# A change to a kernel

A Trainium2 kernel in Tile. Each change is traced through the code before it is run; then its result is given, and at the end why.

## The inputs

From the reference program:

~~~python
D_MODEL = 2048
BATCH = 1
SEQ = 256
DEPTH = 1
N_META = 16
BLOCK_Q = 128
D_MIX = D_MODEL
D_ATTN = D_MIX // 2
D_CONV = D_MIX - D_ATTN
ATTN_HEAD_DIM = 128
N_ATTN_HEADS = D_ATTN // ATTN_HEAD_DIM
CONV_GROUP_DIM = 128
N_CONV_GROUPS = D_CONV // CONV_GROUP_DIM
GROUP_DIM = 128
N_GROUPS = D_MIX // GROUP_DIM
CONV_WIDTH = 3
D_FF = -(-8 * D_MODEL // (3 * 256)) * 256
D_IN = 3 * D_ATTN + 3 * D_CONV + N_ATTN_HEADS
EPS = 1e-6
NEG = -1e30
GRID_W = 64
CTX_LEN = 256
MLA_HEADS = 8
MLA_NOPE = 128
MLA_ROPE = 64
MLA_V = 128
MLA_Q_RANK = 512
MLA_KV_RANK = 512
MLA_SCALE = (MLA_NOPE + MLA_ROPE) ** -0.5
ROPE_BASE = 10000.0
NA_HEADS = 4
NA_HEAD_DIM = 128
NA_KH = 8
NA_KW = 16
NA_SCALE = NA_HEAD_DIM ** -0.5
FN_GROUPS = 4
FN_CH = 128
MLA_WIDTH = MLA_HEADS * MLA_V
NA_WIDTH = NA_HEADS * NA_HEAD_DIM
FN_WIDTH = FN_GROUPS * FN_CH
MIX_WIDTH = MLA_WIDTH + NA_WIDTH + FN_WIDTH
IN_SPLITS = (MLA_Q_RANK, MLA_KV_RANK, MLA_ROPE, NA_WIDTH, NA_WIDTH, NA_WIDTH, FN_WIDTH)
def setup_inputs(seed=0):
    out = dict(first_inputs(seed))
    for name, value in second_inputs(seed + 1).items():
        if name != "x":
            out[name + "_2"] = value
    return out
def setup_inputs(seed=0):
    import zlib
    import numpy as np
    out = dict(_drawn_inputs(seed))
    spreads = {}
    factors = {'out_gain': 3.505,
     'norm_ffn': 4.808,
     'final_norm': 2.731,
     'g_attn_2': 8.0,
     'g_ffn_2': 4.315,
     'g_q_2': 8.0,
     'g_kv_2': 8.0,
     'na_rpb_2': 8.0,
     'conv_b_2': 4.97,
     'g_final_2': 2.781}
    for name, (base, spread) in spreads.items():
        noise = np.random.default_rng([zlib.crc32(name.encode()), seed]).standard_normal(out[name].shape)
        drawn = base * np.exp(spread * noise) if base else spread * noise
        out[name] = __import__('jax').numpy.asarray(drawn.astype(out[name].dtype))
    for name, factor in factors.items():
        out[name] = (out[name] * factor).astype(out[name].dtype)
    return out
~~~

## The kernel

This version passes the check below. Parts that the changes do not touch are left out, as marked.

~~~python
from contextlib import ExitStack
import numpy as np
import concourse.bacc as bacc
import concourse.bass as bass
import concourse.tile as tile
from concourse import mybir
from concourse.bass_utils import run_bass_kernel_spmd
F32 = mybir.dt.float32
F32R = mybir.dt.float32r
AF = mybir.ActivationFunctionType
ALU = mybir.AluOpType
AX = mybir.AxisListType
P = 128
D = 2048
KT = 16
S = 256
NM = 16
TX = S + NM
FF = 44
EPS = 1e-6
NEG = -1e30
NAS = 128 ** -0.5
MLAS = 192 ** -0.5
THIRDS = [(0, 16), (16, 30), (30, 44)]
LN_EXP = "natural_log_exp_and_others"
U = 8
BUFS = {
    "m0": 1, "m1": 1, "m2": 1, "m3": 1, "m4": 1, "m5": 1, "n4": 3, "s2a": 2, "s2b": 2, "s1a": 2, "s1b": 2,
    "s1c": 3, "gr": 2, "gv": 1, "gt": 1, "kr": 1, "nm": 2, "ll": 2, "mx": 2, "ca": 1, "cb": 1, "cc": 1,
}
PHASES = {"w1": 130, "w2": 264, "w3": 122, "w4": 264}
COLS = {}
def _cols():
    o = 0
    for name, n in (
        ("norm_mix", 16), ("out_gain", 16), ("norm_ffn", 16), ("final_norm", 16), ("g_attn", 16),
        ("g_ffn", 16), ("g_final", 16), ("g_q", 4), ("g_kv", 4), ("conv_w", 24), ("conv_w_2", 264),
        ("conv_b_2", 88), ("b_mod", 96), ("b_f", 1),
    ):
        COLS[name] = o
        o += n
    return o
NCOLS = _cols()
class Meter:
    def __init__(self, engine, cost):
        self.engine, self.cost, self.t = engine, cost, 0.0
    def __getattr__(self, name):
        f = getattr(self.engine, name)
        def call(*args, **kw):
            self.t += self.cost(name, args, kw)
            return f(*args, **kw)
        return call
def _free(ap):
    n = 1
    for x in ap.shape[1:]:
        n *= x
    return n
def _dve_cost(name, args, kw):
    out = args[0] if args else kw["out"]
    if name == "memset":
        return 0.0
    n = _free(args[1]) if name == "tensor_reduce" else _free(out)
    return 65 + n / (1.92 if name == "tensor_scalar" else 0.96)
def _pe_cost(name, args, kw):
    rhs = kw.get("rhs", args[1] if len(args) > 1 else None)
    n = _free(rhs)
    if name == "transpose":
        return 110.0
    if rhs.dtype == F32R:
        return 213.0 if n < 256 else 2 + n / 2.4
    return 8 + 4 * n / 2.4
class Stream:
    RAW = 4
    BUFS = 4
    LOOK = 3
    def __init__(self, nc, vector, ctx, tc, drams, hook):
        self.nc, self.vector = nc, vector
        self.drams = [(n, c) for n, cnt in PHASES.items() for c in range(cnt)]
        self.dr = drams
        self.raw_pool = ctx.enter_context(tc.tile_pool(name="wraw", bufs=self.RAW))
        self.w_pool = ctx.enter_context(tc.tile_pool(name="wsplit", bufs=self.BUFS))
        self.hook = hook
        self.order = {n: [] for n in PHASES}
        self.pos = 0
        self.loaded = 0
        self.prepped = 0
        self.raw = {}
        self.units = {}
    def load(self, n):
        while self.loaded < min(n, len(self.drams)):
            name, c = self.drams[self.loaded]
            t = self.raw_pool.tile([P, U, P], F32, tag="raw", name="raw")
            self.nc.sync.dma_start(out=t, in_=self.dr[name][c])
            self.raw[self.loaded] = t
            self.loaded += 1
    def prep(self, u):
        while self.prepped <= min(u, len(self.drams) - 1):
# ... lines 98 to 100 left out
            wh = self.w_pool.tile([P, U, P], F32R, tag="wh", name="wh")
            wl = self.w_pool.tile([P, U, P], F32R, tag="wl", name="wl")
            self.nc.scalar.copy(wh, src)
            self.vector.tensor_tensor(wl, src, wh.bitcast(F32), op=ALU.subtract)
            self.units[v] = (wh, wl)
            self.units.pop(v - self.BUFS, None)
# ... lines 107 to 109 left out
    def take(self, key, look=None):
        u, i = divmod(self.pos, U)
        self.order[self.drams[u][0]].append(key)
        self.prep(u + (self.LOOK if look is None else look))
        self.pos += 1
        wh, wl = self.units[u]
        return wh, wl, i
    def pad(self):
        while self.pos % U:
            self.order[self.drams[self.pos // U][0]].append(None)
            self.pos += 1
def body(tc, d, ctx):
    nc = tc.nc
    V, A, T, G = Meter(nc.vector, _dve_cost), nc.scalar, Meter(nc.tensor, _pe_cost), nc.gpsimd
    const = ctx.enter_context(tc.tile_pool(name="const", bufs=1))
    big = ctx.enter_context(tc.tile_pool(name="big", bufs=1))
    scr = ctx.enter_context(tc.tile_pool(name="scr", bufs=1))
    pp = ctx.enter_context(tc.tile_pool(name="pp", bufs=3, space=bass.MemoryType.PSUM))
    ps2 = ctx.enter_context(tc.tile_pool(name="ps2", bufs=2, space=bass.MemoryType.PSUM))
    ps1 = ctx.enter_context(tc.tile_pool(name="ps1", bufs=1, space=bass.MemoryType.PSUM))
    tasks = []
    def tick():
        for g in list(tasks):
            try:
                next(g)
            except StopIteration:
                tasks.remove(g)
    def go(g):
        if next(g, tasks) is not tasks:
            tasks.append(g)
    def drain_until(act, k):
        while k not in act.done:
            tick()
    def drain():
        while tasks:
            tick()
    def pj():
        return pp.tile([P, 512], F32, tag="pj", name="pj")
    def st(shape, tag, dt=F32):
        return scr.tile(shape, dt, tag=tag, name=tag, bufs=BUFS[tag])
    MODW = 1024
    mod = {"i": 0, "ld": 0, "on": False, "ln": True}
    mod_list = [("A", kh, ct) for kh in range(2) for ct in range(32)]
    mod_list += [("B", kh, ct) for kh in range(2) for ct in range(32, 96)]
    mod_raw = {}
    mod_bc = {}
    modx = const.tile([P, 2, 96], F32, name="modx")
    modc = const.tile([P, 2, 32], F32, name="modc")
    def mod_load_one():
        sec, kh, ct = mod_list[mod["ld"]]
        if (sec, kh) not in mod_bc:
            mod_bc.clear()
            t = st([P, MODW], "m3")
            G.dma_start(out=t, in_=d["c_bc"][kh])
            tt = None
            if sec == "A":
                tt = st([P, MODW], "m4")
                G.dma_start(out=tt, in_=d["cc_bc"][kh])
            mod_bc[sec, kh] = (t, tt)
        t = st([P, MODW], "m%d" % (mod["ld"] % 3))
        G.dma_start(out=t, in_=d["w_mod"][kh, ct])
        mod_raw[mod["ld"]] = t
        mod["ld"] += 1
    def mod_load():
        i = mod["i"]
        while mod["ld"] < min(i + 3, len(mod_list)) and mod_list[mod["ld"]][:2] == mod_list[i][:2]:
            mod_load_one()
    def mod_gen():
        while mod["i"] < len(mod_list):
            i = mod["i"]
            sec, kh, ct = mod_list[i]
            mod_load()
            t, tt = mod_bc[sec, kh]
            if i == 0 or mod_list[i - 1][:2] != (sec, kh):
                yield
                yield
                A.activation(t, t, AF.Silu)
                if tt is not None:
                    A.activation(tt, tt, AF.Silu)
                if mod["ln"]:
                    A.preload_act_table_set(LN_EXP)
                yield
            raw = mod_raw.pop(i)
            if sec == "A":
                junk = st([P, MODW], "m5", mybir.dt.bfloat16)
                V.tensor_tensor_reduce(junk, raw, tt, 1.0, 0.0, ALU.mult, ALU.add, modc[:, kh, ct:ct + 1])
                yield
            V.tensor_tensor_reduce(raw, raw, t, 1.0, 0.0, ALU.mult, ALU.add, modx[:, kh, ct:ct + 1])
            mod["i"] += 1
            if mod["i"] < len(mod_list):
                mod_load()
            yield
    mod["gen"] = mod_gen()
    def mod_one():
        next(mod["gen"], None)
    def hook():
        tick()
        V.t = max(V.t, T.t - 3000)
        if mod["on"] and mod["i"] < len(mod_list):
            while V.t + 1000 < T.t and mod["i"] < len(mod_list):
                t = V.t
                mod_one()
                if V.t == t:
                    break
    ws = Stream(nc, V, ctx, tc, d, hook)
    cols = const.tile([P, NCOLS], F32, name="cols")
    A.preload_act_table_set(LN_EXP)
    nc.sync.dma_start(out=cols, in_=d["cols"])
    resid = const.tile([P, KT, TX], F32, name="resid")
    xr = resid[:, :, NM:TX]
    for g in range(4):
        nc.sync.dma_start(out=resid[:, 4 * g:4 * g + 4, :], in_=d["xT"][:, 4 * g:4 * g + 4, :])
        ws.load(g + 1)
    ident = const.tile([P, P], F32, name="ident")
    nc.sync.dma_start(out=ident, in_=d["ident"])
    ones = const.tile([P, P], F32, name="ones")
    V.memset(ones, 1.0)
    def col(name, i, n=1):
        o = COLS[name] + i
        return cols[:, o:o + n]
    class Act:
        def __init__(self, parts):
            self.t = []
            self.done = set()
            for tl, n in parts:
                self.t += [(tl, i) for i in range(n)]
        def h(self, k, a=None, b=None):
            tl, i = self.t[k]
            return tl[:, i, 0, a:b]
        def l(self, k, a=None, b=None):
            tl, i = self.t[k]
            return tl[:, i, 1, a:b]
    def slots_a(n):
        return Act([
            (big.tile([P, 8, 2, n], F32R, tag="A1", name="A1"), 8),
            (big.tile([P, 4, 2, n], F32R, tag="A2a", name="A2a"), 4),
            (big.tile([P, 4, 2, n], F32R, tag="A2b", name="A2b"), 4),
        ])
    def slots_b(n):
        return Act([
            (big.tile([P, 8, 2, n], F32R, tag="B1", name="B1"), 8),
            (big.tile([P, 8, 2, n], F32R, tag="B2", name="B2"), 8),
        ])
    def split_from(act, k, src):
        h = act.h(k)
        A.copy(h, src)
        V.tensor_tensor(act.l(k), src, h.bitcast(F32), op=ALU.subtract)
        act.done.add(k)
    def mm3(out, tk, act, k, a, b, start, stop):
        wh, wl, i = tk
        assert k in act.done
        T.matmul(out, lhsT=wh[:, i, :], rhs=act.h(k, a, b), start=start, stop=False)
        T.matmul(out, lhsT=wh[:, i, :], rhs=act.l(k, a, b), start=False, stop=False)
        T.matmul(out, lhsT=wl[:, i, :], rhs=act.h(k, a, b), start=False, stop=stop)
    def proj(keys, act, ks, a, b, mid=None):
        pss = [pj() for _ in keys]
        for n, k in enumerate(ks):
            for (w, c), ps in zip(keys, pss):
                mm3(ps[:, :b - a], ws.take((w, k, c)), act, k, a, b, n == 0, n == len(ks) - 1)
            if mid is not None:
                mid(n)
        return pss
    def proj_nat(w, act, nk, toks, c0, look=None, taken=None):
        pss = [pj() for _ in toks]
        for k in range(nk):
            if taken is None:
                tk = [ws.take((w, k, c0 + c)) for c in range(4)]
            else:
                tk = taken[k]
            wh, wl, i = tk[0]
            assert i % 4 == 0
            for t, ps in zip(toks, pss):
                xh, xl = act.h(k, P * t, P * t + P), act.l(k, P * t, P * t + P)
                T.matmul(ps, lhsT=xh, rhs=wh[:, i:i + 4, :], start=k == 0, stop=False)
                T.matmul(ps, lhsT=xh, rhs=wl[:, i:i + 4, :], start=False, stop=False)
                T.matmul(ps, lhsT=xl, rhs=wh[:, i:i + 4, :], start=False, stop=k == nk - 1)
        return pss
    def po(shape=(P, 512)):
        return ps1.tile(list(shape), F32, tag="po", name="po")
    def rsqrt(v, out):
        t = st([P, v.shape[-1]], "gt")
        A.activation(out, v, AF.Ln)
        A.activation(out, out, AF.Exp, scale=-0.5)
        A.activation(t, out, AF.Square)
        V.scalar_tensor_tensor(out=t, in0=t, scalar=-0.5, in1=v, op0=ALU.mult, op1=ALU.mult)
        V.scalar_tensor_tensor(out=out, in0=t, scalar=1.5, in1=out, op0=ALU.add, op1=ALU.mult)
    def rstd_of(ps, n, out):
        v = st([P, out.shape[-1]], "gv")
        V.tensor_scalar(v, ps, 1.0 / n, EPS, op0=ALU.mult, op1=ALU.add)
        rsqrt(v, out)
    h1 = slots_b(TX)
    acc = const.tile([P, 512], F32, name="acc")
    accs = st([P, TX], "s2b")
    def x_prep(k):
        g = col("norm_mix", k)
        h = h1.h(k)
        A.activation(h, resid[:, k, :], AF.Copy, scale=g)
        V.scalar_tensor_tensor(
            out=h1.l(k), in0=resid[:, k, :], scalar=g, in1=h.bitcast(F32), op0=ALU.mult, op1=ALU.subtract
        )
        h1.done.add(k)
        x = resid[:, k, :]
        if k == 0:
# ... lines 313 to 325 left out
    def x_stat():
        ps = po()
        T.matmul(ps[:, :TX], lhsT=ones, rhs=accs, start=True, stop=False)
        T.matmul(ps[:, :TX], lhsT=ones, rhs=acc[:, :TX], start=False, stop=True)
        rstd_of(ps[:, :TX], D, rstd)
        A.activation(rstd_sq, rstd, AF.Square)
# ... lines 332 to 337 left out
    mask0, mask1 = masks[:, 0:144], masks[:, 144:]
    sel = st([8, 8 * P], "ca")
    nc.sync.dma_start(out=sel, in_=d["sel"])
    csums = st([8, 2, 256 + TX], "cb")
    csum = [csums[:, 0, :], csums[:, 1, :]]
    V.memset(csums[:, :, 0:256], 0.0)
    y1 = slots_a(S)
    ALLK = list(range(KT))
    cs_box = {}
    def f_evac(ps):
        ft = st([8, 3, TX], "n4")
        fw = st([8, 2, TX], "n4")
        z, t, s = (ft[:, i, :] for i in range(3))
        w, q = fw[:, 0, :], fw[:, 1, :]
        V.tensor_tensor(z, ps[0:8, :TX], rstd[0:8, :], op=ALU.mult)
        V.tensor_scalar(z, z, col("b_f", 0)[0:8], None, op0=ALU.add)
        yield
        A.activation(t, z, AF.Abs)
        A.activation(t, t, AF.Tanh, scale=0.5)
        A.preload_act_table_set(LN_EXP)
        yield
        V.tensor_scalar(s, t, 3.0, None, op0=ALU.add)
        V.reciprocal(s, s)
        V.tensor_scalar(t, t, -1.0, 1.0, op0=ALU.mult, op1=ALU.add)
        V.tensor_tensor(s, s, t, op=ALU.mult)
        V.tensor_tensor(w, s, s, op=ALU.mult)
        V.tensor_scalar(q, w, 1.0 / 17.0, None, op0=ALU.mult)
        for i in range(7, 0, -1):
            V.scalar_tensor_tensor(out=q, in0=q, scalar=1.0 / (2 * i + 1), in1=w, op0=ALU.add, op1=ALU.mult)
        yield
        V.scalar_tensor_tensor(out=q, in0=q, scalar=1.0, in1=s, op0=ALU.add, op1=ALU.mult)
        V.tensor_scalar(z, z, 0.0, None, op0=ALU.min)
        V.scalar_tensor_tensor(
            out=csum[0][:, 256:], in0=q, scalar=-2.0, in1=z, op0=ALU.mult, op1=ALU.add
        )
        step, cur = 1, 0
        while step < TX:
            a, b = csum[cur], csum[1 - cur]
            V.tensor_tensor(b[:, 256:], a[:, 256:], a[:, 256 - step:256 + TX - step], op=ALU.add)
            step *= 2
            cur = 1 - cur
            if step == 16:
                yield
        cs_box["t"] = csum[cur]
    def gnorm(z, sq, j):
        yield
        yield
        ps = po()
        T.matmul(ps[:, :S], lhsT=ones, rhs=sq, start=True, stop=True)
        r = st([P, S], "gr")
        rstd_of(ps[:, :S], P, r)
        yield
        V.scalar_tensor_tensor(out=z, in0=z, scalar=col("out_gain", j), in1=r, op0=ALU.mult, op1=ALU.mult)
        split_from(y1, j, z)
    def attn1(h, q, hd):
        while "t" not in cs_box:
            yield
        yield
        cs = cs_box["t"]
        k, vt = hd[:, 0:TX], hd[:, TX:2 * TX]
        sc = []
        for i, n in ((0, 144), (1, TX)):
            ps = ps2.tile([P, 512], F32, tag="S", name="S")
            T.matmul(ps[:, :n], lhsT=q[:, P * i:P * i + P], rhs=k[:, :n], start=True, stop=False)
            T.matmul(ps[:, :n], lhsT=sel[:, P * h:P * h + P], rhs=cs[:, 256:256 + n], start=False, stop=True)
            sc.append(ps)
        tv = po()
        T.transpose(tv[:, 0:128], vt[:, 16:144], ident)
        T.transpose(tv[:, 128:256], vt[:, 144:272], ident)
        T.transpose(tv[0:16, 256:384], vt[:, 0:16], ident)
        vn = st([P, 384], "s2a")
        prob = []
        nm = st([P, 2], "nm")
        l = st([P, 2], "ll")
        for i, n in ((0, 144), (1, TX)):
            p = hd[:, 3 * TX:3 * TX + n] if i == 0 else hd[:, 2 * TX:3 * TX]
            V.tensor_tensor_reduce(
                p, sc[i][:, :n], mask0 if i == 0 else mask1, -1.0, -NEG * 10, ALU.add, ALU.min, nm[:, i:i + 1]
            )
            prob.append(p)
        A.copy(vn[:, 0:256], tv[:, 0:256])
        A.copy(vn[0:16, 256:384], tv[0:16, 256:384])
        for i, n in ((0, 144), (1, TX)):
            A.activation(
                prob[i], prob[i], AF.Exp, bias=nm[:, i:i + 1], scale=-1.0, accum_out=l[:, i:i + 1]
            )
        V.reciprocal(l, l)
        for i, n in ((0, 144), (1, TX)):
            V.tensor_scalar(prob[i], prob[i], l[:, i:i + 1], None, op0=ALU.mult)
        yield
        yield
        t0 = ps2.tile([P, 512], F32, tag="T", name="T0")
        t1 = ps2.tile([P, 512], F32, tag="T", name="T1")
        T.transpose(t0[:, 0:128], prob[0][:, 16:144], ident)
        T.transpose(t0[:, 128:256], prob[1][:, 16:144], ident)
        T.transpose(t0[:, 256:384], prob[1][:, 144:272], ident)
        T.transpose(t1[0:16, 0:128], prob[0][:, 0:16], ident)
        T.transpose(t1[0:16, 128:256], prob[1][:, 0:16], ident)
        ptm = st([P, 512 + 128], "s2b")
        pt, pm = ptm[:, 0:384], ptm[0:16, 384:640]
        A.copy(pt, t0[:, :384])
        V.tensor_copy(pm, t1[0:16, :256])
        yield
        ps = po()
        T.matmul(ps[:, :S], lhsT=vn[:, 0:128], rhs=pt[:, 0:256], start=True, stop=False)
        T.matmul(ps[:, :S], lhsT=vn[0:16, 256:384], rhs=pm, start=False, stop=False)
        T.matmul(ps[:, 128:256], lhsT=vn[:, 128:256], rhs=pt[:, 256:384], start=False, stop=True)
        o = st([P, S], "s1b")
        sq = st([P, S], "s1c")
        A.copy(o, ps[:, :S])
        A.activation(sq, ps[:, :S], AF.Square)
        yield from gnorm(o, sq, h)
    def q_evac(ps):
        q = st([P, S], "s1a")
        V.scalar_tensor_tensor(out=q, in0=ps[:, :S], scalar=NAS, in1=rstd[:, NM:], op0=ALU.mult, op1=ALU.mult)
        return q
    def kv_evac(ps, t):
        V.tensor_tensor(t, ps[:, :TX], rstd, op=ALU.mult)
    def head_tile():
        return st([P, 4 * TX], "n4")
    def first_group():
        pss = [pj() for _ in range(3)]
        keys = [("w_in_f", 0), ("w_in", 0), ("w_in", 8)]
        rng = [(0, TX), (NM, TX), (0, TX)]
        for k in ALLK:
            for (w, c), (a, b), ps in zip(keys, rng, pss):
                mm3(ps[:, :b - a], ws.take((w, k, c)), h1, k, a, b, k == 0, k == KT - 1)
            if k == 13:
                x_stat()
        return pss
    pf, pq, pk = first_group()
    q = q_evac(pq)
    hd = head_tile()
    kv_evac(pk, hd[:, 0:TX])
    go(f_evac(pf))
    mod["on"] = True
    for h in range(8):
        if h > 0:
            q = q_evac(proj([("w_in", h)], h1, ALLK, NM, TX)[0])
            hd = head_tile()
            kv_evac(proj([("w_in", 8 + h)], h1, ALLK, 0, TX)[0], hd[:, 0:TX])
        kv_evac(proj([("w_in", 16 + h)], h1, ALLK, 0, TX)[0], hd[:, TX:2 * TX])
        go(attn1(h, q, hd))
    def conv_mix(ps, gc, u, y, box, j):
        V.tensor_tensor(u, ps[:, :258], gc, op=ALU.mult)
        V.tensor_tensor(u, u, rstd_sq[:, 14:TX], op=ALU.mult)
        yield
        A.activation(y, u[:, 2:258], AF.Copy, scale=col("conv_w", 16 + j))
        yield
        V.scalar_tensor_tensor(out=y, in0=u[:, 1:257], scalar=col("conv_w", 8 + j), in1=y, op0=ALU.mult, op1=ALU.add)
        V.scalar_tensor_tensor(out=y, in0=u[:, 0:256], scalar=col("conv_w", j), in1=y, op0=ALU.mult, op1=ALU.add)
        V.tensor_tensor(y, y, rstd[:, NM:], op=ALU.mult)
        box.append(y)
    def conv_out(ps, box, j):
        while not box:
            yield
        y = box[0]
        z = st([P, S], "s1b")
        sq = st([P, S], "s1c")
        V.tensor_tensor(z, ps[:, :S], y, op=ALU.mult)
        yield
        A.activation(sq, z, AF.Square)
        yield from gnorm(z, sq, 8 + j)
    for j in range(8):
        ps = proj([("w_in", 32 + j)], h1, ALLK, 14, TX)[0]
        cv = st([P, 3, TX], "n4")
        gc, u, y = cv[:, 0, :258], cv[:, 1, :258], cv[:, 2, :S]
        A.copy(gc, ps[:, :258])
        box = []
        go(conv_mix(proj([("w_in", 40 + j)], h1, ALLK, 14, TX)[0], gc, u, y, box, j))
        go(conv_out(proj([("w_in", 24 + j)], h1, ALLK, NM, TX)[0], box, j))
    ws.pad()
    hf = slots_b(S)
    def acc_add(sq, first):
        if first:
            V.tensor_copy(acc[:, :S], sq)
        else:
            V.tensor_tensor(acc[:, :S], acc[:, :S], sq, op=ALU.add)
    def out1_evac(ps, j):
        V.tensor_tensor(xr[:, j, :], xr[:, j, :], ps[:, :S], op=ALU.add)
        yield
        g = col("norm_ffn", j)
        h = hf.h(j)
        sq = st([P, S], "s1c")
        A.activation(h, xr[:, j, :], AF.Copy, scale=g)
        A.activation(sq, xr[:, j, :], AF.Square)
        yield
        V.scalar_tensor_tensor(
            out=hf.l(j), in0=xr[:, j, :], scalar=g, in1=h.bitcast(F32), op0=ALU.mult, op1=ALU.subtract
        )
        hf.done.add(j)
        acc_add(sq, j == 0)
    def groups_first(n, first):
        yield list(range(first))
        for j in range(first, n):
            yield [j]
    for js in groups_first(KT, 3):
        mid = (lambda n: drain() if n == 14 else None) if len(js) > 1 else None
        pss = proj([("w_out", j) for j in js], y1, ALLK, 0, S, mid)
        for j, ps in zip(js, pss):
            go(out1_evac(ps, j))
    ws.pad()
    rf = st([P, S], "kr")
    def ffn1_stat():
        ps = po()
        T.matmul(ps[:, :S], lhsT=ones, rhs=acc[:, :S], start=True, stop=True)
        rstd_of(ps[:, :S], D, rf)
    def g_evac(ps, g):
        t = g["t"] = st([P, S], "s1b")
        V.tensor_tensor(t, ps[:, :S], rf, op=ALU.mult)
        yield
        A.activation(t, t, AF.Silu)
        yield
        V.tensor_tensor(t, t, rf, op=ALU.mult)
        g["done"] = True
    def u_evac(ps, g, act, i):
        while "done" not in g:
            yield
        g = g["t"]
        V.tensor_tensor(g, ps[:, :S], g, op=ALU.mult)
        yield
        h = act.h(i)
        A.copy(h, g)
        yield
        V.tensor_tensor(act.l(i), g, h.bitcast(F32), op=ALU.subtract)
        act.done.add(i)
    mod["ln"] = False
    act = slots_a(S)
    acc2 = acc
    def down1_evac(ps, j, last):
        V.tensor_tensor(xr[:, j, :], xr[:, j, :], ps[:, :S], op=ALU.add)
        if last:
            yield
            sq = st([P, 512], "s2a")
            A.activation(sq[:, 0:S], xr[:, j, :], AF.Square)
            A.activation(sq[:, S:], xr[:, j, :], AF.Square, scale=col("final_norm", j))
            yield
            if j == 0:
                V.tensor_copy(acc2, sq)
            else:
                V.tensor_tensor(acc2, acc2, sq, op=ALU.add)
    ctx_state = {}
    def mod_finish_a():
        for t, n in ((modx, 96), (modc, 32)):
            V.tensor_tensor(t[:, 0, 0:32], t[:, 0, 0:32], t[:, 1, 0:32], op=ALU.add)
            V.tensor_tensor(t[:, 0, 0:32], t[:, 0, 0:32], col("b_mod", 0, 32), op=ALU.add)
            V.scalar_tensor_tensor(
                out=t[:, 1, 0:16], in0=t[:, 0, 16:32], scalar=1.0, in1=col("g_attn", 0, 16),
                op0=ALU.add, op1=ALU.mult,
            )
    def mod_finish_b():
        V.tensor_tensor(modx[:, 0, 32:96], modx[:, 0, 32:96], modx[:, 1, 32:96], op=ALU.add)
        V.tensor_tensor(modx[:, 0, 32:96], modx[:, 0, 32:96], col("b_mod", 32, 64), op=ALU.add)
        V.scalar_tensor_tensor(
            out=modx[:, 1, 64:80], in0=modx[:, 0, 64:80], scalar=1.0, in1=col("g_ffn", 0, 16),
            op0=ALU.add, op1=ALU.mult,
        )
    def norm_group(src, r, gt, go_, sht, sho, dst, g):
        t = st([P, 4, S], "n4")
        rb = r.unsqueeze(1).to_broadcast([P, 4, S])
        V.tensor_tensor(t, src, rb, op=ALU.mult)
        yield
        for i in range(4):
            k = 4 * g + i
            A.activation(
                t[:, i, :], t[:, i, :], AF.Identity,
                scale=gt[:, go_ + k:go_ + k + 1], bias=sht[:, sho + k:sho + k + 1],
            )
            A.copy(dst.h(k), t[:, i, :])
        yield
        for i in range(4):
            k = 4 * g + i
            V.tensor_tensor(dst.l(k), t[:, i, :], dst.h(k).bitcast(F32), op=ALU.subtract)
            dst.done.add(k)
    def ctx_prep():
        mod_finish_a()
        ca = st([P, 4, S], "n4")
        for g in range(4):
            t = st([P, 4, S], "n4") if g else ca
            G.dma_start(out=t, in_=d["ctxT"][:, 4 * g:4 * g + 4, :])
            A.activation(t, t, AF.Square)
            if g:
                V.tensor_tensor(ca, ca, t, op=ALU.add)
            yield
        V.tensor_tensor(ca[:, 0:2, :], ca[:, 0:2, :], ca[:, 2:4, :], op=ALU.add)
        V.tensor_tensor(ca[:, 0, :], ca[:, 0, :], ca[:, 1, :], op=ALU.add)
        yield
        ps = po()
        T.matmul(ps[:, :S], lhsT=ones, rhs=ca[:, 0, :], start=True, stop=True)
        rc = st([P, S], "gr")
        rstd_of(ps[:, :S], D, rc)
        yield
        ch = slots_b(S)
        ctx_state["h"] = ch
        for g in range(4):
            t = st([P, 4, S], "n4")
            G.dma_start(out=t, in_=d["ctxT"][:, 4 * g:4 * g + 4, :])
            yield
            yield from norm_group(t, rc, modc[:, 1, :], 0, modc[:, 0, :], 0, ch, g)
    first = True
    for ti, (f0, f1) in enumerate(THIRDS):
        act.done.clear()
        lst = [(w, f) for f in range(f0, f1) for w in ("w_gate", "w_up")]
        g = None
        i = 0
        while i < len(lst):
            n = 3 if first else 1
            mid = (lambda n: ffn1_stat() if n == 8 else None) if first else None
            first = False
            keys = lst[i:i + n]
            pss = proj(keys, hf, ALLK, 0, S, mid)
            for (w, f), ps in zip(keys, pss):
                if w == "w_gate":
                    g = {}
                    go(g_evac(ps, g))
                else:
                    go(u_evac(ps, g, act, f - f0))
            i += n
        last = ti == 2
        if last:
            while mod["i"] < len(mod_list):
                mod_one()
            A.preload_act_table_set(LN_EXP)
            go(ctx_prep())
        for j in range(KT):
            ps = pj()
            for k in range(f0, f1):
                if k == f1 - 1 and j == 0:
                    drain_until(act, k - f0)
                mm3(ps[:, :S], ws.take(("w_down", k, j)), act, k - f0, 0, S, k == f0, k == f1 - 1)
            go(down1_evac(ps, j, last))
    ws.pad()
    mod_finish_b()
    xh = slots_a(S)
    def x2_norm():
        for _ in range(4):
            yield
        ps = po()
        T.matmul(ps, lhsT=ones, rhs=acc2, start=True, stop=True)
        r1 = st([P, S], "gr")
        r2 = st([P, S], "gr")
        v2 = st([P, S], "s1a")
        V.tensor_copy(v2, ps[:, S:])
        rstd_of(ps[:, :S], D, r1)
        yield
        t = st([P, S], "s1a")
        V.tensor_tensor(t, r1, r1, op=ALU.mult)
        V.tensor_tensor(t, t, v2, op=ALU.mult)
        rstd_of(t, D, r2)
        yield
        for g in range(4):
            for i in range(4):
                k = 4 * g + i
                V.scalar_tensor_tensor(
                    out=xr[:, k, :], in0=xr[:, k, :], scalar=col("final_norm", k), in1=r1,
                    op0=ALU.mult, op1=ALU.mult,
                )
            yield
            yield from norm_group(xr[:, 4 * g:4 * g + 4, :], r2, modx[:, 1, :], 0, modx[:, 0, :], 0, xh, g)
            yield
    kns = [st([P, 2, 512], "m%d" % i) for i in range(2)]
    vns = [st([P, 2, 512], "m%d" % i) for i in (2, 3)]
    kr = st([P, 512], "kr")
    ckvc = st([P, 4, S], "m4")
    def kn(h):
        return kns[h // 2][:, h % 2, :]
    def vn(t):
        return vns[t // 2][:, t % 2, :]
# ... lines 706 to 708 left out
    cb = st([P, 4, S], "cb")
# ... lines 710 to 712 left out
    cc = st([P, 3 * P], "cc")
# ... lines 714 to 725 left out
        ps = po()
# ... lines 727 to 735 left out
        ps = proj([("kn", c)], ch, ALLK, 0, S)[0]
        A.copy(kn(c)[:, S:], ps[:, :S])
    for c in range(4):
        ps = proj([("ckv", c)], ch, ALLK, 0, S)[0]
        A.copy(ckvc[:, c, :], ps[:, :S])
    ps = proj([("kr", 0)], ch, ALLK, 0, S)[0]
    A.copy(kr[:, S:], ps[:, :S])
    for t, ps in enumerate(proj_nat("vn", ch, KT, (0, 1), 0)):
        A.copy(vn(2 + t), ps)
    go(lat_norm(ckvc, "g_kv"))
    mla_in = big.tile([P, 16, S], F32, tag="B1", name="mla_in")
    qn, fx, cq, ckv = (mla_in[:, 4 * i:4 * i + 4, :] for i in range(4))
    y2b = big.tile([P, 8, 2, S], F32R, tag="B2", name="y2b")
    def y2_split(tl, i, src):
        h = tl[:, i, 0, :]
        A.copy(h, src)
        V.tensor_tensor(tl[:, i, 1, :], src, h.bitcast(F32), op=ALU.subtract)
    def softmax_tail(prob, l):
        V.reciprocal(l, l)
        for i in range(2):
            V.tensor_scalar(prob[i], prob[i], l[:, i:i + 1], None, op0=ALU.mult)
    def pv(prob, vsl, tl, i, gap=2):
        pts = []
        for half in range(2):
            tp = ps2.tile([P, 512], F32, tag="T", name="T0")
# ... lines 761 to 772 left out
        for _ in range(gap):
            yield
        ps = po()
# ... lines 776 to 781 left out
    def na_head(h):
# ... lines 783 to 786 left out
        nm = st([P, 2], "nm")
        l = st([P, 2], "ll")
        prob = []
        for qi in range(2):
            ps = ps2.tile([P, 512], F32, tag="S", name="S")
# ... lines 792 to 800 left out
    def fourier(g):
        x = fx[:, g, :]
        ps = ps2.tile([P, 512], F32, tag="S", name="S")
# ... lines 804 to 808 left out
        ps = pj()
# ... lines 810 to 819 left out
        ps = ps2.tile([P, 512], F32, tag="T", name="T0")
        T.matmul(ps[:, :S], lhsT=wfn[:, g, :], rhs=sp, start=True, stop=True)
        y2_split(y2b, 4 + g, ps[:, :S])
    def seq(*gens):
        for g in gens:
            yield from g
            yield
    for c in range(4):
        ps = proj([("qn", c)], xh, ALLK, 0, S)[0]
        A.activation(qn[:, c, :], ps[:, :S], AF.Copy, scale=NAS)
    for c in range(4):
        ps = proj([("kn", c)], xh, ALLK, 0, S)[0]
        A.copy(kn(c)[:, :S], ps[:, :S])
    for t, ps in enumerate(proj_nat("vn", xh, KT, (0, 1), 0)):
# ... lines 834 to 836 left out
        ps = proj([("ckv", c)], xh, ALLK, 0, S)[0]
# ... lines 838 to 840 left out
        ps = proj([("cq", c)], xh, ALLK, 0, S)[0]
        A.copy(cq[:, c, :], ps[:, :S])
    go(lat_norm(cq, "g_q"))
    def rope_apply(dst, raw):
        ps = po()
        T.matmul(ps[:, :S], lhsT=perm, rhs=raw, start=True, stop=True)
        t = st([P, S], "s1c")
        V.tensor_tensor(t, ps[:, :S], rope[:, 1, :], op=ALU.mult)
        V.tensor_tensor(dst, raw, rope[:, 0, :], op=ALU.mult)
        V.tensor_tensor(dst, dst, t, op=ALU.add)
    ps = proj([("kr", 0)], xh, ALLK, 0, S)[0]
    A.copy(kr[:, :S], ps[:, :S])
    for c in range(4):
        ps = proj([("fx", c)], xh, ALLK, 0, S)[0]
# ... lines 855 to 859 left out
    ckvt = big.tile([P, 4, 2, 512], F32R, tag="A1", name="ckvn")
    cqt = big.tile([P, 4, 2, S], F32R, tag="A2a", name="cqn")
    ckvn, cqn = Act([(ckvt, 4)]), Act([(cqt, 4)])
    ckvn.done |= {0, 1, 2, 3}
    cqn.done |= {0, 1, 2, 3}
    def half_split(tl, i, a, src):
        h = tl[:, i, 0, a:a + S]
        A.copy(h, src)
        V.tensor_tensor(tl[:, i, 1, a:a + S], src, h.bitcast(F32), op=ALU.subtract)
# ... lines 869 to 880 left out
        for _ in g:
            pass
    vm = [None, None]
    def v_half(g):
        tk = [[ws.take(("uv", k, 4 * g + c), look=2 if k > 1 else None) for c in range(4)] for k in range(4)]
        if g == 0:
            t0 = big.tile([P, 4, 512], F32, tag="A2b", name="vm0")
# ... lines 888 to 900 left out
    def tick_slow():
        for g in list(slow):
            if next(g, slow) is slow:
                slow.remove(g)
    def mla_head(h, q, qr, k):
        e = 64 * (h % 2)
        pr = st([P, 2, 512], "n4")
        mx = st([P, 2], "mx")
        nm = st([P, 2], "nm")
        l = st([P, 2], "ll")
        prob = []
        for qi in range(2):
            ps = ps2.tile([P, 512], F32, tag="S", name="S")
            T.matmul(ps, lhsT=q[:, P * qi:P * qi + P], rhs=k, start=True, stop=False)
            T.matmul(ps, lhsT=qr[e:e + 64, P * qi:P * qi + P], rhs=kr[e:e + 64, :], start=False, stop=True)
            V.tensor_reduce(mx[:, qi:qi + 1], ps, axis=AX.X, op=ALU.max)
            V.tensor_scalar(nm[:, qi:qi + 1], mx[:, qi:qi + 1], -MLAS, None, op0=ALU.mult)
            p = pr[:, qi, :]
            A.activation(p, ps, AF.Exp, bias=nm[:, qi:qi + 1], scale=MLAS, accum_out=l[:, qi:qi + 1])
            prob.append(p)
        softmax_tail(prob, l)
        yield
        v = vm[h // 4]
        yield from pv(prob, lambda t: v[t][:, P * (h % 4):P * (h % 4) + P], y2a_box["t"], h, 1)
    KQ = list(range(4))
    y2a_box["t"] = big.tile([P, 8, 2, S], F32R, tag="B1", name="y2a")
    qr = None
    v_half(0)
    for h in range(8):
        if h == 3:
            v_half(1)
        if h % 2 == 0:
            ps = proj([("uqr", h // 2)], cqn, KQ, 0, S)[0]
            qr = st([P, S], "s1b")
            A.copy(qr, ps[:, :S])
        ps = proj([("uqn", h)], cqn, KQ, 0, S)[0]
        q = st([P, S], "s1a")
        A.copy(q, ps[:, :S])
        ps = proj([("uk", h)], ckvn, KQ, 0, 512)[0]
        k_ = st([P, 512], "s2a")
        V.tensor_copy(k_, ps)
        if h % 2 == 0:
            rope_apply(qr, qr)
        tick_slow()
        slow.append(mla_head(h, q, qr, k_))
    ws.pad()
    y2 = Act([(y2a_box["t"], 8), (y2b, 8)])
    y2.done |= set(range(16))
    K2 = list(range(8, 16)) + list(range(8))
    def out2_evac(ps, j):
        V.scalar_tensor_tensor(
            out=xr[:, j, :], in0=ps[:, :S], scalar=modx[:, 0, 32 + j:33 + j], in1=xr[:, j, :],
            op0=ALU.mult, op1=ALU.add,
        )
        yield
        sq = st([P, S], "s1c")
        A.activation(sq, xr[:, j, :], AF.Square)
        yield
        acc_add(sq, j == 0)
    def out2_mid(n):
        if n in (1, 5, 9):
            tick_slow()
        if n == 9:
            assert not slow
    for js in groups_first(KT, 3):
        pss = proj([("w_out2", j) for j in js], y2, K2, 0, S, out2_mid if len(js) > 1 else None)
        for j, ps in zip(js, pss):
            go(out2_evac(ps, j))
    ws.pad()
    hf2 = slots_a(S)
    drain()
    ps = po()
    T.matmul(ps[:, :S], lhsT=ones, rhs=acc[:, :S], start=True, stop=True)
    r = st([P, S], "gr")
    rstd_of(ps[:, :S], D, r)
    for g in range(4):
        for _ in norm_group(xr[:, 4 * g:4 * g + 4, :], r, modx[:, 1, :], 64, modx[:, 0, :], 48, hf2, g):
            pass
    act2 = slots_b(S)
    def conv_evac(ps, c, tag):
        y = st([P, S], tag)
        w = [col("conv_w_2", 88 * j + c) for j in range(3)]
        A.activation(y, ps[:, :S], AF.Identity, scale=w[1], bias=col("conv_b_2", c))
        V.scalar_tensor_tensor(
            out=y[:, 1:], in0=ps[:, 0:S - 1], scalar=w[0], in1=y[:, 1:], op0=ALU.mult, op1=ALU.add
        )
        V.scalar_tensor_tensor(
            out=y[:, :S - 1], in0=ps[:, 1:S], scalar=w[2], in1=y[:, :S - 1], op0=ALU.mult, op1=ALU.add
        )
        return y
    first = True
    for ti, (f0, f1) in enumerate(THIRDS):
        lst = [c for f in range(f0, f1) for c in (f, FF + f)]
        g = None
        i = 0
        while i < len(lst):
            n = 3 if first else 1
            first = False
            keys = [("w_up2", c) for c in lst[i:i + n]]
            pss = proj(keys, hf2, ALLK, 0, S)
            for (_, c), ps in zip(keys, pss):
                if c < FF:
                    g = conv_evac(ps, c, "s1b")
                    A.activation(g, g, AF.Silu)
                else:
                    y = conv_evac(ps, c, "s1a")
                    V.tensor_tensor(y, y, g, op=ALU.mult)
                    split_from(act2, c - FF - f0, y)
            i += n
        last = ti == 2
        for j in range(KT):
            ps = pj()
            for k in range(f0, f1):
                mm3(ps[:, :S], ws.take(("w_down2", k, j)), act2, k - f0, 0, S, k == f0, k == f1 - 1)
            V.scalar_tensor_tensor(
                out=xr[:, j, :], in0=ps[:, :S], scalar=modx[:, 0, 80 + j:81 + j], in1=xr[:, j, :],
                op0=ALU.mult, op1=ALU.add,
            )
            if last:
                if j == 0:
                    A.preload_act_table_set(LN_EXP)
                sq = st([P, S], "s1c")
                A.activation(sq, xr[:, j, :], AF.Square)
                acc_add(sq, j == 0)
                A.activation(xr[:, j, :], xr[:, j, :], AF.Copy, scale=col("g_final", j))
    ws.pad()
    ps = po()
    T.matmul(ps[:, :S], lhsT=ones, rhs=acc[:, :S], start=True, stop=True)
    r = st([P, S], "gr")
    rstd_of(ps[:, :S], D, r)
    for g in range(4):
        o = st([P, 4, S], "n4")
        V.tensor_tensor(o, xr[:, 4 * g:4 * g + 4, :], r.unsqueeze(1).to_broadcast([P, 4, S]), op=ALU.mult)
        nc.sync.dma_start(out=d["out"][:, 4 * g:4 * g + 4, :], in_=o)
    assert ws.pos == U * len(ws.drams)
    return ws.order
SHAPES = {
    "cols": [P, NCOLS], "xT": [P, KT, TX], "ctxT": [P, KT, S], "ident": [P, P], "masks": [P, 144 + TX],
    "sel": [8, 8 * P], "w_mod": [2, 96, P, 1024], "c_bc": [2, P, 1024],
    "cc_bc": [2, P, 1024], "perm": [P, P], "rope": [P, 2, S], "dftc": [P, 2 * P], "dftl": [P, 2, 2, S],
# ... lines 1041 to 1043 left out
def build():
    nc = bacc.Bacc("TRN2", target_bir_lowering=False, num_devices=1)
    d = {n: nc.dram_tensor(n, s, F32, kind="ExternalInput").ap() for n, s in SHAPES.items()}
    d["out"] = nc.dram_tensor("out", [P, KT, S], F32, kind="ExternalOutput").ap()
    with tile.TileContext(nc) as tc, ExitStack() as ctx:
        with tc.manual_schedule():
            order = body(tc, d, ctx)
    nc.finalize()
    return nc, order
def _colform(a):
    return np.ascontiguousarray(np.asarray(a).reshape(-1, P).T)
# ... lines 1055 to 1059 left out
    m1 = np.zeros((P, TX), np.float32)
# ... lines 1061 to 1089 left out
def _na_bias(rpb):
    q = np.arange(S)
    r, w = q // 64, q % 64
    start = np.clip(w - 8, 0, 64 - 16)
    inside = (w[None, :] >= start[:, None]) & (w[None, :] < start[:, None] + 16)
    rr = r[None, :] - r[:, None] + 7
    rc = np.where(inside, w[None, :] - w[:, None] + 15, 0)
    b = np.zeros((4, S, 512), np.float32)
    b[:, :, :S] = np.where(inside[None], rpb[:, rr, rc], np.float32(NEG))
    return np.ascontiguousarray(b.reshape(4, 2, P, 512).transpose(0, 2, 1, 3))
# ... lines 1100 to 1123 left out
    for nm, a in (("c_bc", c_2), ("cc_bc", c_ctx_2)):
# ... lines 1125 to 1155 left out
~~~

## The check

Each version is built for the chip and then run in the instruction-level simulator with its race detector on. The run must end, and the outputs must be finite and agree with the reference within bounds. A version can fail by a data race, a semaphore race, a deadlock, NaN or inf, wrong values, a read of memory that it has not written, or a refusal by the build. The simulator fills memory that was never written with NaN and refuses most reads of bytes that still belong to an earlier tile. Tile gives a tile its slot at its first write; tiles of one tag take their slots in the order in which the code first writes them, while other ready work may be reordered; a deadlock over slots is found when the kernel is built.

## Change 1, to the kernel above

~~~diff
--- before.py
+++ after.py
@@ -22,11 +22,12 @@
 NAS = 128 ** -0.5
 MLAS = 192 ** -0.5
 THIRDS = [(0, 16), (16, 30), (30, 44)]
+MOD_PER_NS = 0.27e-3
 LN_EXP = "natural_log_exp_and_others"
 U = 8
 BUFS = {
     "m0": 1, "m1": 1, "m2": 1, "m3": 1, "m4": 1, "m5": 1, "n4": 3, "s2a": 2, "s2b": 2, "s1a": 2, "s1b": 2,
-    "s1c": 3, "gr": 2, "gv": 1, "gt": 1, "kr": 1, "nm": 2, "ll": 2, "mx": 2, "ca": 1, "cb": 1, "cc": 1,
+    "s1c": 5, "gr": 2, "gv": 1, "gt": 1, "kr": 1, "nm": 2, "ll": 2, "mx": 2, "ca": 1, "cb": 1, "cc": 1,
 }
 PHASES = {"w1": 130, "w2": 264, "w3": 122, "w4": 264}
 COLS = {}
@@ -148,7 +149,7 @@
     def st(shape, tag, dt=F32):
         return scr.tile(shape, dt, tag=tag, name=tag, bufs=BUFS[tag])
     MODW = 1024
-    mod = {"i": 0, "ld": 0, "on": False, "ln": True}
+    mod = {"i": 0, "ld": 0, "on": False, "ln": True, "n": 0, "t0": 0.0}
     mod_list = [("A", kh, ct) for kh in range(2) for ct in range(32)]
     mod_list += [("B", kh, ct) for kh in range(2) for ct in range(32, 96)]
     mod_raw = {}
@@ -206,11 +207,12 @@
         tick()
         V.t = max(V.t, T.t - 3000)
         if mod["on"] and mod["i"] < len(mod_list):
-            while V.t + 1000 < T.t and mod["i"] < len(mod_list):
+            while V.t + 1000 < T.t and mod["i"] < len(mod_list) and mod["n"] < (T.t - mod["t0"]) * MOD_PER_NS:
                 t = V.t
                 mod_one()
                 if V.t == t:
                     break
+                mod["n"] += 1
     ws = Stream(nc, V, ctx, tc, d, hook)
     cols = const.tile([P, NCOLS], F32, name="cols")
     A.preload_act_table_set(LN_EXP)
@@ -229,6 +231,7 @@
         return cols[:, o:o + n]
     class Act:
         def __init__(self, parts):
+            self.parts = parts
             self.t = []
             self.done = set()
             for tl, n in parts:
@@ -262,7 +265,7 @@
         T.matmul(out, lhsT=wh[:, i, :], rhs=act.l(k, a, b), start=False, stop=False)
         T.matmul(out, lhsT=wl[:, i, :], rhs=act.h(k, a, b), start=False, stop=stop)
     def proj(keys, act, ks, a, b, mid=None):
-        pss = [pj() for _ in keys]
+        pss = [pj() if i < 3 else ps2.tile([P, 512], F32, tag="S", name="S") for i in range(len(keys))]
         for n, k in enumerate(ks):
             for (w, c), ps in zip(keys, pss):
                 mm3(ps[:, :b - a], ws.take((w, k, c)), act, k, a, b, n == 0, n == len(ks) - 1)
@@ -382,6 +385,7 @@
     def gnorm(z, sq, j):
         yield
         yield
+        yield
         ps = po()
         T.matmul(ps[:, :S], lhsT=ones, rhs=sq, start=True, stop=True)
         r = st([P, S], "gr")
@@ -392,7 +396,8 @@
     def attn1(h, q, hd):
         while "t" not in cs_box:
             yield
-        yield
+        for _ in range(4 if h == 0 else 2):
+            yield
         cs = cs_box["t"]
         k, vt = hd[:, 0:TX], hd[:, TX:2 * TX]
         sc = []
@@ -471,6 +476,7 @@
     kv_evac(pk, hd[:, 0:TX])
     go(f_evac(pf))
     mod["on"] = True
+    mod["t0"] = T.t
     for h in range(8):
         if h > 0:
             q = q_evac(proj([("w_in", h)], h1, ALLK, NM, TX)[0])
@@ -531,7 +537,9 @@
         yield list(range(first))
         for j in range(first, n):
             yield [j]
-    for js in groups_first(KT, 3):
+    mod["on"] = False
+    for js in groups_first(KT, 5):
+        mod["on"] = len(js) == 1
         mid = (lambda n: drain() if n == 14 else None) if len(js) > 1 else None
         pss = proj([("w_out", j) for j in js], y1, ALLK, 0, S, mid)
         for j, ps in zip(js, pss):
@@ -641,7 +649,7 @@
         g = None
         i = 0
         while i < len(lst):
-            n = 3 if first else 1
+            n = 5 if first else 1
             mid = (lambda n: ffn1_stat() if n == 8 else None) if first else None
             first = False
             keys = lst[i:i + n]
@@ -947,6 +955,7 @@
     y2 = Act([(y2a_box["t"], 8), (y2b, 8)])
     y2.done |= set(range(16))
     K2 = list(range(8, 16)) + list(range(8))
+    hf2 = slots_a(S + 2)
     def out2_evac(ps, j):
         V.scalar_tensor_tensor(
             out=xr[:, j, :], in0=ps[:, :S], scalar=modx[:, 0, 32 + j:33 + j], in1=xr[:, j, :],
@@ -954,63 +963,93 @@
         )
         yield
         sq = st([P, S], "s1c")
+        g = modx[:, 1, 64 + j:65 + j]
+        h = hf2.h(j, 0, S)
+        A.activation(h, xr[:, j, :], AF.Copy, scale=g)
         A.activation(sq, xr[:, j, :], AF.Square)
         yield
+        V.scalar_tensor_tensor(
+            out=hf2.l(j, 0, S), in0=xr[:, j, :], scalar=g, in1=h.bitcast(F32), op0=ALU.mult, op1=ALU.subtract
+        )
+        hf2.done.add(j)
         acc_add(sq, j == 0)
+    def shift_cols():
+        for (tl, n), k0 in zip(hf2.parts, (0, 8, 12)):
+            sh = modx[:, 0, 48 + k0:48 + k0 + n].unsqueeze(2).to_broadcast([P, n, 2])
+            A.copy(tl[:, :, 0, S:S + 2], sh)
+            V.tensor_tensor(tl[:, :, 1, S:S + 2], sh, tl[:, :, 0, S:S + 2].bitcast(F32), op=ALU.subtract)
     def out2_mid(n):
         if n in (1, 5, 9):
             tick_slow()
         if n == 9:
             assert not slow
-    for js in groups_first(KT, 3):
+    for js in groups_first(KT, 5):
         pss = proj([("w_out2", j) for j in js], y2, K2, 0, S, out2_mid if len(js) > 1 else None)
+        if len(js) > 1:
+            shift_cols()
         for j, ps in zip(js, pss):
             go(out2_evac(ps, j))
     ws.pad()
-    hf2 = slots_a(S)
-    drain()
-    ps = po()
-    T.matmul(ps[:, :S], lhsT=ones, rhs=acc[:, :S], start=True, stop=True)
-    r = st([P, S], "gr")
-    rstd_of(ps[:, :S], D, r)
-    for g in range(4):
-        for _ in norm_group(xr[:, 4 * g:4 * g + 4, :], r, modx[:, 1, :], 64, modx[:, 0, :], 48, hf2, g):
-            pass
+    rf2 = st([P, S], "gr")
+    def ffn2_stat():
+        ps = po()
+        T.matmul(ps[:, :S], lhsT=ones, rhs=acc[:, :S], start=True, stop=True)
+        rstd_of(ps[:, :S], D, rf2)
     act2 = slots_b(S)
-    def conv_evac(ps, c, tag):
-        y = st([P, S], tag)
+    def conv_evac(ps, c, box):
+        u = st([P, S], "s1c")
+        s1 = st([P, 1], "nm")
+        y = st([P, S], "s1b" if c < FF else "s1a")
         w = [col("conv_w_2", 88 * j + c) for j in range(3)]
-        A.activation(y, ps[:, :S], AF.Identity, scale=w[1], bias=col("conv_b_2", c))
+        V.tensor_tensor(u, ps[:, :S], rf2, op=ALU.mult)
+        A.copy(s1, ps[:, S:S + 1])
+        yield
+        A.activation(u, u, AF.Identity, bias=s1)
+        A.activation(y, u, AF.Identity, scale=w[1], bias=col("conv_b_2", c))
+        yield
         V.scalar_tensor_tensor(
-            out=y[:, 1:], in0=ps[:, 0:S - 1], scalar=w[0], in1=y[:, 1:], op0=ALU.mult, op1=ALU.add
+            out=y[:, 1:], in0=u[:, 0:S - 1], scalar=w[0], in1=y[:, 1:], op0=ALU.mult, op1=ALU.add
         )
         V.scalar_tensor_tensor(
-            out=y[:, :S - 1], in0=ps[:, 1:S], scalar=w[2], in1=y[:, :S - 1], op0=ALU.mult, op1=ALU.add
+            out=y[:, :S - 1], in0=u[:, 1:S], scalar=w[2], in1=y[:, :S - 1], op0=ALU.mult, op1=ALU.add
         )
-        return y
+        yield
+        if c < FF:
+            A.activation(y, y, AF.Silu)
+            box["g"] = y
+            return
+        V.tensor_tensor(y, y, box["g"], op=ALU.mult)
+        yield
+        i = box["i"]
+        h = act2.h(i)
+        A.copy(h, y)
+        yield
+        V.tensor_tensor(act2.l(i), y, h.bitcast(F32), op=ALU.subtract)
+        act2.done.add(i)
     first = True
     for ti, (f0, f1) in enumerate(THIRDS):
+        act2.done.clear()
         lst = [c for f in range(f0, f1) for c in (f, FF + f)]
-        g = None
         i = 0
         while i < len(lst):
-            n = 3 if first else 1
-            first = False
+            n = 5 if first else 1
+            mid = (lambda n: ffn2_stat() if n == 8 else None) if first else None
             keys = [("w_up2", c) for c in lst[i:i + n]]
-            pss = proj(keys, hf2, ALLK, 0, S)
+            pss = proj(keys, hf2, ALLK, 0, S + 2, mid)
             for (_, c), ps in zip(keys, pss):
                 if c < FF:
-                    g = conv_evac(ps, c, "s1b")
-                    A.activation(g, g, AF.Silu)
-                else:
-                    y = conv_evac(ps, c, "s1a")
-                    V.tensor_tensor(y, y, g, op=ALU.mult)
-                    split_from(act2, c - FF - f0, y)
+                    box = {"i": c - f0}
+                go(conv_evac(ps, c, box))
+                if first:
+                    drain()
+            first = False
             i += n
         last = ti == 2
         for j in range(KT):
             ps = pj()
             for k in range(f0, f1):
+                if k == f1 - 1 and j == 0:
+                    drain_until(act2, k - f0)
                 mm3(ps[:, :S], ws.take(("w_down2", k, j)), act2, k - f0, 0, S, k == f0, k == f1 - 1)
             V.scalar_tensor_tensor(
                 out=xr[:, j, :], in0=ps[:, :S], scalar=modx[:, 0, 80 + j:81 + j], in1=xr[:, j, :],
~~~

### Trace

1. The hunks in order.
 - `MOD_PER_NS` is added and `"s1c"` goes from 3 to 5 slots (each 1024 bytes for `[P, S]`).
 - `mod` gains `n` and `t0`; the hook's while gets a rate bound.
 - `Act` keeps `parts`.
 - `proj` takes `pj` for its first three accumulators and `ps2` tag `"S"` for the rest.
 - `gnorm` gets one more yield; `attn1` waits 4 or 2 yields.
 - `w_out`, the first FFN group and `w_out2` run in first groups of 5 instead of 3, with `mod["on"]` toggled round `w_out`.
 - `hf2` becomes `slots_a(S + 2)`, written in `out2_evac` and `shift_cols`.
 - The second FFN normalises late with `rf2`; `conv_evac` is a generator; `drain_until(act2, ...)` is added.

2. PSUM count. `pp` has 3 banks, `ps2` has tags `S` and `T` with 2 each, `ps1` has one: 3 + 4 + 1 = 8, unchanged. A five-key `proj` holds all three `pj` slots and both `S` slots from `n == 0` until the evacuations emitted after `n == 15`. Thus nobody else can hold an `S` tile during such a group. Four places need checking against that.

3. SBUF. `s1c` grows by at least 2048 bytes. A1 becomes 8·2·258·4 = 16512 against 16384, and A2a and A2b become 8256 against 8192 each: 256 more, so at least 2304 in all. Visible items:
 - wraw 16384 and wsplit 32768 make 49152.
 - big: 16512 + 8256 + 8256 + 17408 + 17408 = 67840.
 - const: cols 2372, resid 17408, acc 2048, ident and ones 1024, modx and modc 1024, together 23876.
 - scr: m0 to m4 20480, m5 at least 2048, n4 13056, s2a 4096, s2b 5120, s1a and s1b at least 4096, s1c at least 5120, gr 2048, gv and gt 2176, kr at least 2048, ca 4096, cb 4224, cc at least 1536, together at least 70144.

 The sum is 211012 of about 212992 bytes. The homes of `rstd`, `rstd_sq` and `masks` are left out, so the total cannot be formed. A refusal for space stays open, not shown.

4. Rate limit in the hook. Does an unfinished mod list lose data? Before `ctx_prep` stands `while mod["i"] < len(mod_list): mod_one()`, so all 192 entries are issued whatever the rate. `modx` is complete before `mod_finish_b`. Closed.

5. Attention delays. Ticks come with the units, 8 takes each, assuming the left-out part of `prep` calls the hook once a unit. `f_evac` ends at tick 4; `attn1(0)` is started at tick 2, yields at 4, 5, 6 and 7 and issues its scores at tick 8. `q2` is written after tick 10, so the `s1a` slot of `q0` has had its reader emitted. `hd3` is written about 16 ticks after `attn1(0)` starts, past the last read of `hd0`. In the conv part `z` (`s1b`) lives about 5 ticks and one comes every 6. These hold.

6. `w_out` group of five. Are any `S` users still pending? The last `attn1` has 8·3·2 = 48 ticks of conv projections behind it; pending tasks are conv `gnorm`s, which use `po`. `mid` at `n == 14` drains them, before `k = 15` needs `y1` slot 15. Five `out1_evac` generators take five `s1c` tiles in one tick, which matches the new 5. Sound.

7. First FFN group of five: gate, up, gate, up, gate. `g_evac` writes an `s1b` tile in its first step, so three are written by consecutive `go` calls; `s1b` has 2 slots. The readers of the first tile (`A.activation(t, t, AF.Silu)`, the second multiply by `rf`, and `u_evac`) are emitted only by later ticks. Is that a lock? If the vector queue under `manual_schedule` keeps code order, the third write waits on a slot whose last reader, `V.tensor_tensor(act.l(i), g, ...)`, stands behind it on the same engine. If ready work is pulled forward, the first gate can finish. The printed lines do not settle how far `manual_schedule` fixes the order, so this is a likely lock but not one for every schedule.

8. `w_out2` group of five. The head loop ends at `h == 7` with `tick_slow()` and then `slow.append(mla_head(h, q, qr, k_))`. So `mla_head(7)` has not issued any instruction when `ws.pad()` and the group start. Its first step runs at `out2_mid(1)`.

9. Trip by hand: `keys` has 5 entries, so `pss[3]` and `pss[4]` are `S` tiles. At `n = 0`, `k = 8`: `mm3` writes all five accumulators with `start=True`; both `S` slots are taken. At `n = 1`, `k = 9`: written again, then `out2_mid(1)` calls `tick_slow()`, and `mla_head(7)` runs `ps = ps2.tile([P, 512], F32, tag="S", name="S")` and its score matmuls. This third `S` tile needs a slot of `pss[3]` or `pss[4]`.

10. When are those released? Their last readers are in `out2_evac`, reached after `n = 15`, `k = 7`. The matmuls at `k = 7` read `y2` slot 7, i.e. `y2a_box["t"]` at head 7, which `pv` of `mla_head(7)` writes from `prob`, which comes from the very scores that wait for the slot. The cycle is: score matmul of head 7 → release of `pss[3]` → its `k = 7` matmul → `y2a` head 7 → score matmul of head 7.

11. Could reordering break it? Tiles of one tag are first written in code order, so head 7 cannot obtain `S` before `pss[3]` and `pss[4]`; and the rest is true data dependence. With three keys no `S` was held, so the older form had no such edge. `assert not slow` at `n == 9` is a code-order test and does not help. Left-out parts of `pv` cannot matter, because the printed score lines already wait.

12. Later parts, briefly. `hf2` reuses A1, A2a and A2b, whose tenants are the `ckvn`, `cqn` and `vm0` tiles; `shift_cols` and the evacuations write them after the group, so all heads' reads come earlier. Columns 256 and 257 are written before `proj(..., S + 2)`. Without the shift pass, `u = ps·rf2 + s1` with `s1` from column 256 is the correct algebra. In the first second-FFN group `drain()` follows each `go`, so `s1b` stays bounded there.

13. Weighing. The `S` cycle in steps 9 to 11 exists on every schedule. The `s1b` wait in step 7 points to the same kind of failure and is earlier in the code. A space refusal would come instead only through unseen tiles. The forecast is a deadlock over slots found when the kernel is built.

Verdict before the run: it deadlocks (chance of passing: 3 in 100).

### Result

The version deadlocked.

~~~text
DeadlockException: Deadlock detected!
Tile raw_5610 (needed by I-5611, InstDMACopy from kernel.py::94) is waiting for a slot of tag 'raw' (without tag= or offset=, a tile's tag is its name) of pool 'wraw' (bufs=4); all of that tag's slots are held by raw_5471, raw_5503, raw_5536, raw_5568.
Tile m1_5686 (needed by I-5687, InstDMACopy from kernel.py::171) is waiting for a slot of tag 'm1' (without tag= or offset=, a tile's tag is its name) of pool 'scr' (bufs=1); all of that tag's slots are held by m1_5431.
Tile s1b_5603 (needed by I-5604, InstTensorTensor from kernel.py::52) is waiting for a slot of tag 's1b' (without tag= or offset=, a tile's tag is its name) of pool 'scr' (bufs=2); all of that tag's slots are held by s1b_5599, s1b_5601.
If the tiles on a line above must be live at the same time, raise bufs= for their tag or give some of them another tag.
  line 1145, in kernel: nc, order = build()
  line 1087, in build: with tile.TileContext(nc) as tc, ExitStack() as ctx:
~~~

## Trying a fix

Step 7 found it: the message's `s1b_5603` is the third gate's tile, while `s1b_5599` and `s1b_5601` hold both slots. Draining after each evacuation frees them, without more SBUF. Steps 9 to 11 are mended too: head 7's scores go before the `w_out2` group.

~~~diff
--- before.py
+++ after.py
@@ -661,4 +661,6 @@
                 else:
                     go(u_evac(ps, g, act, f - f0))
+                if n > 1:
+                    drain()
             i += n
         last = ti == 2
@@ -953,4 +955,5 @@
         slow.append(mla_head(h, q, qr, k_))
     ws.pad()
+    tick_slow()
     y2 = Act([(y2a_box["t"], 8), (y2b, 8)])
     y2.done |= set(range(16))
~~~

Each `u_evac` now issues its last read of a gate tile before the next gate writes `s1b`, so two slots suffice. The extra `tick_slow()` puts head 7's scores ahead of `pss[3]` and `pss[4]`; its two remaining steps fall at `n` 1 and 5. No tile grows. Left open are the SBUF total of step 3, left-out tile users in `pv`, and any later lock or wrong value that the first deadlock hid. Chance of passing: 83 in 100.

The patched version passed the check.

The run confirms that both hunks together pass the check, though the patched version was not run on a chip. Neither hunk was run alone, so no run shows that the `tick_slow()` hunk is necessary; its need rests on the printed code. The patch cures the fault and keeps all the groups of five. It gives up the interleaving of the first FFN group's evacuations and of head 7's scores with the `w_out2` group. That head 7's remaining steps fall at `n` 1 and 5 rests on left-out lines of `pv`.

## Why change 1 failed

A tile takes its slot at its first write, as the check's statement says; that it keeps the slot until its last reader is inferred from the message's "held by". In code order the third gate's write stands ahead of the vector readers that would free a slot, and the reported lock shows that the build did not move those readers forward. In this order a group may therefore write only as many gate tiles as `s1b` has slots before the readers are emitted. With `n = 3` the group held two gates, which fitted. The `raw` and `m1` waits are likely consequences, not separate faults.

On a chip. The build stops while the instructions are being ordered, so no program exists and nothing reaches a chip.

The trace in hindsight. The forecast was right. The trace rested chiefly on another cause, the `S` cycle of steps 8 to 11; the reported fault is in step 7, ranked second.

Step 7, "a likely lock but not one for every schedule": under this kernel's `manual_schedule` the build reports exactly this lock. Its "three are written by consecutive `go` calls" is also off: they are the first, third and fifth of five.

The `S` cycle follows from the printed code, but the message does not name it, and no run had it as the only fault. The patched version lacks it, because `tick_slow()` issues head 7's scores before the group takes the `S` slots.

Step 3's space doubt is settled: the patched version has the same tile sizes and passes. Step 5 assumed the left-out tick in `prep`.

To carry over. When a projection group grows, count for each scratch tag how many tiles its evacuation generators write before any tick emits their last readers, and compare with `bufs`. Do the same for accumulators borrowed from a tag that a task resumed inside the group also needs.
